# A change to a kernel

A Trainium2 kernel in raw Bass. Each change is traced through the code before it is run; then its result is given, and at the end why.

## The inputs

From the reference program:

~~~python
D_MODEL = 1024
BATCH = 1
SEQ = 256
DEPTH = 1
DEC_BATCH = 8
DEC_SEQ = 1
PAST_LEN = 2048
PAGE_SIZE = 128
N_META = 16
D_POOL = D_MODEL // 2
N_POOL_GROUPS = 4
POOL_GROUP = D_POOL // N_POOL_GROUPS
POOL_WINDOWS = (2, 4, 8, 16)
POOL_BUF = max(POOL_WINDOWS) - 1
D_CONV = D_MODEL // 2
CONV_WIDTH = 3
CONV_BUF = CONV_WIDTH - 1
D_IN_PROJ = D_POOL + 3 * D_CONV + 2 * D_MODEL
N_EXPERTS = 32
TOP_K = 4
D_FF = D_MODEL
SWIGLU_LIMIT = 7.0
SWIGLU_ALPHA = 1.702
MOE_BLOCK = 128
RMS_EPS = 1e-5
kernel_name = 'hybrid_pool_shortconv_moe_step'
_drawn_inputs = setup_inputs
def setup_inputs(seed: int = 0) -> dict:
    key = jax.random.key(seed)
    ks = jax.random.split(key, 24)
    n = jax.random.normal
    f32 = jnp.float32
    return {
        'x_prompt': n(ks[0], (BATCH, SEQ, D_MODEL), f32),
        'x_sample': n(ks[1], (DEC_BATCH, DEC_SEQ, D_MODEL), f32),
        'state_pool': n(ks[2], (DEPTH, DEC_BATCH, POOL_BUF, D_POOL), f32),
        'state_conv': n(ks[3], (DEPTH, DEC_BATCH, CONV_BUF, D_CONV), f32),
        'meta_tokens': n(ks[4], (N_META, D_MODEL), f32),
        'g_mix': 1.0 + 0.01 * n(ks[5], (DEPTH, D_MODEL), f32),
        'w_in': n(ks[6], (DEPTH, D_MODEL, D_IN_PROJ), f32) * D_MODEL ** -0.5,
        'w_pool_grp': n(ks[7], (DEPTH, N_POOL_GROUPS, POOL_GROUP, POOL_GROUP), f32) * POOL_GROUP ** -0.5,
        'pool_scale': 1.0 + 0.02 * n(ks[8], (DEPTH, D_POOL), f32),
        'w_pool_up': n(ks[9], (DEPTH, D_POOL, D_MODEL), f32) * D_POOL ** -0.5,
        'w_conv': n(ks[10], (DEPTH, CONV_WIDTH, D_CONV), f32) * CONV_WIDTH ** -0.5,
        'w_conv_out': n(ks[11], (DEPTH, D_CONV, D_MODEL), f32) * D_CONV ** -0.5,
        'w_o': n(ks[12], (DEPTH, D_MODEL, D_MODEL), f32) * D_MODEL ** -0.5,
        'g_ffn': 1.0 + 0.01 * n(ks[13], (DEPTH, D_MODEL), f32),
        'w_router': n(ks[14], (DEPTH, D_MODEL, N_EXPERTS), f32) * D_MODEL ** -0.5,
        'b_router': 0.01 * n(ks[15], (DEPTH, N_EXPERTS), f32),
        'w_gu': n(ks[16], (DEPTH, N_EXPERTS, D_MODEL, 2 * D_FF), f32) * D_MODEL ** -0.5,
        'b_gu': 0.01 * n(ks[17], (DEPTH, N_EXPERTS, 2 * D_FF), f32),
        'w_down': n(ks[18], (DEPTH, N_EXPERTS, D_FF, D_MODEL), f32) * D_FF ** -0.5,
        'b_down': 0.01 * n(ks[19], (DEPTH, N_EXPERTS, D_MODEL), f32),
        'g_final': 1.0 + 0.01 * n(ks[20], (D_MODEL,), f32),
    }
def setup_inputs(seed=0):
    import zlib
    import numpy as np
    out = dict(_drawn_inputs(seed))
    spreads = {}
    factors = {'b_gu': 8.0, 'b_down': 8.0, 'g_final': 5.868}
    for name, (base, spread) in spreads.items():
        noise = np.random.default_rng([zlib.crc32(name.encode()), seed]).standard_normal(out[name].shape)
        drawn = base * np.exp(spread * noise) if base else spread * noise
        out[name] = __import__('jax').numpy.asarray(drawn.astype(out[name].dtype))
    for name, factor in factors.items():
        out[name] = (out[name] * factor).astype(out[name].dtype)
    return out
~~~

## The kernel

This version passes the check below. Parts that the changes do not touch are left out, as marked.

~~~python
from contextlib import ExitStack
import concourse.bass as bass
from concourse import mybir
ALU = mybir.AluOpType
ACT = mybir.ActivationFunctionType
# ... lines 6 to 11 stand in the diff
D = 1024
KT = D // P
HALF = 512
CH = HALF // P
META, PROMPT, SAMPLE = 16, 256, 8
TOK = PROMPT + SAMPLE
COLS = META + TOK
NT = 3
WINDOWS = (2, 4, 8, 16)
PBUF, CBUF, CW = 15, 2, 3
E, TOPK = 32, 4
SLOTS = 64
# ... lines 24 to 30 stand in the diff
          y_prompt, y_sample, new_pool_prompt, new_conv_prompt, new_pool_sample, new_conv_sample):
    with ExitStack() as ctx:
        def sb(name, shape, dt=F32):
            return ctx.enter_context(nc.sbuf_tensor(name, shape, dt))
        def sem(name):
            return ctx.enter_context(nc.semaphore(name))
# ... lines 37 to 49 stand in the diff
        slot_gate = sb("slot_gate", [P, 1])
        actT = sb("actT", [P, CH, 2, SLOTS])
# ... lines 52 to 58 stand in the diff
        PS = ctx.enter_context(nc.psum_tensor("PS", [P, 8, HALF], F32))
        hgu = work[:, 0:1024]
# ... lines 61 to 63 left out
        tail_u = work[:, 544:1056]
        tail_cv = work[:, 1056:1568]
# ... lines 66 to 72 stand in the diff
        cT = low[:, 3360:4480].rearrange("p (k t) -> p k t", t=COLS)
        bT = low[:, 4480:5536].rearrange("p (k t) -> p k t", t=TOK)
        cvT = low[:, 5536:6656].rearrange("p (k t) -> p k t", t=COLS)
        gatesT = low[:, 6656:10880].rearrange("p (k t) -> p k t", t=TOK)
        pmT = low[:, 10880:11936].rearrange("p (k t) -> p k t", t=TOK)
# ... lines 78 to 102 stand in the diff
        top = route(NT * 8).rearrange("p (t e) -> p t e", e=8)
        topi = route(NT * 8).rearrange("p (t e) -> p t e", e=8)
# ... lines 105 to 108 left out
        hot = route(NT * TOPK * E).rearrange("p (t k e) -> p t k e", k=TOPK, e=E)
        hotg = route(NT * TOPK * E).rearrange("p (t k e) -> p t k e", k=TOPK, e=E)
# ... lines 111 to 117 stand in the diff
        pool_up = gu_ring[:, 0:2, :].rearrange("p s n -> p (s n)").rearrange("p (k n) -> p k n", k=CH)
        conv_out = gu_ring[:, 2:4, :].rearrange("p s n -> p (s n)").rearrange("p (k n) -> p k n", k=CH)
        win_landed = [sem(f"win_landed{s}") for s in range(KT)]
# ... lines 121 to 126 left out
        late_landed = sem("late_landed")
        consts = sem("consts")
        rows_turned = sem("rows_turned")
# ... lines 130 to 136 stand in the diff
        z_kept = sem("z_kept")
        cv_done = sem("cv_done")
# ... lines 139 to 147 left out
        wo_done = sem("wo_done")
        samp_staged = sem("samp_staged")
        resid = sem("resid")
        x2_turned = sem("x2_turned")
        x2_kept = sem("x2_kept")
# ... lines 153 to 158 left out
        gt_kept = sem("gt_kept")
        bd_done = sem("bd_done")
        more_ready = sem("more_ready")
        stored = sem("stored")
        gu_landed = [sem(f"gu_landed{s}") for s in range(2 * KT)]
        down_landed = [sem(f"down_landed{q}") for q in range(CH)]
        gu_used = sem("gu_used")
        down_used = sem("down_used")
        pick_ready = sem("pick_ready")
# ... lines 168 to 184 left out
        act_ready = sem("act_ready")
        high_ready = sem("high_ready")
# ... lines 187 to 192 stand in the diff
        def z_evacuated(pe, n):
            if n < 12:
                pe.wait_ge(z_kept, n + 1)
            elif n < 16:
                pe.wait_ge(cv_done, n - 11)
# ... lines 198 to 200 left out
        def _(sp):
# ... lines 202 to 220 left out
            def load_gu(e, parity, k, dynamic):
                src = w_gu[0, bass.ds(e, 1), k * P:(k + 1) * P, :].rearrange("a p n -> (a p) n") if dynamic \
                    else w_gu[0, e, k * P:(k + 1) * P, :]
                sp.dma_start(gu_ring[:, KT * parity + k, :], src).then_inc(gu_landed[KT * parity + k], 16)
            def load_down(e, q, dynamic):
                src = w_down[0, bass.ds(e, 1), 2 * q * P:(2 * q + 2) * P, :].rearrange("a (k p) n -> p (a k) n", p=P) \
                    if dynamic else w_down[0, e, 2 * q * P:(2 * q + 2) * P, :].rearrange("(k p) n -> p k n", p=P)
                sp.dma_start(down_ring[:, 2 * q:2 * q + 2, :], src).then_inc(down_landed[q], 16)
            for k in (4, 5, 6, 7, 0, 1, 2, 3):
                if k >= 4:
                    sp.wait_ge(z_done, 2 * (8 + k) + 2)
                else:
# ... lines 233 to 243 stand in the diff
                    sp.wait_ge(down_used, 4 * i + (q - 3))
                    load_down(e, q, True)
            def item_gu(i, e, parity):
                for k in range(KT):
                    sp.wait_ge(gu_used, 8 * i + (k - 15))
                    load_gu(e, parity, k, True)
            with sp.Fori(0, E // 2 - 1) as pair:
                i = sp.snap(2 * pair + 1)
                e1 = sp.snap(2 * pair + 2)
                e2 = sp.snap(2 * pair + 3)
                item_gu(i + 1, e1, 0)
# ... lines 255 to 273 stand in the diff
                sp.wait_ge(fin, t + 1)
                sp.dma_start(y_prompt[0, t * P:(t + 1) * P, :], Y[:, t, :]).then_inc(stored, 16)
            sp.wait_ge(fin, 3)
            sp.dma_start(y_sample[:, 0, :], Y[0:SAMPLE, 2, :]).then_inc(stored, 16)
            sp.wait_ge(stored, 16 * 9)
# ... lines 279 to 285 stand in the diff
            pool.wait_ge(consts, 4)
# ... lines 287 to 293 stand in the diff
        def _(act):
            act.dma_start(Y[:, 0, :], x_prompt[0, 0:P, :]).then_inc(x_landed, 16)
            act.dma_start(Y[:, 1, :], x_prompt[0, P:2 * P, :]).then_inc(x_landed, 16)
            act.dma_start(Y[0:SAMPLE, 2, :], x_sample[:, 0, :]).then_inc(x_landed, 16)
            act.dma_start(Y[SAMPLE:SAMPLE + META, 2, :], meta_tokens).then_inc(x_landed, 16)
            def sum_squares(t, rows, squares):
                nc.scalar.activation(squares, Y[rows, t, :], ACT.Square,
                                     accum_out=stat[rows, 0, t:t + 1]).then_inc(squared, 1)
            act.wait_ge(x_landed, 64)
            act.wait_ge(dve, 2)
# ... lines 304 to 310 stand in the diff
            act.dma_start(new_conv_sample[0, :, 0:CBUF - 1, :], state_conv[0, :, 1:CBUF, :]).then_inc(stored, 16)
            for n in range(12):
                dst, cols = ((uT, COLS), (cT, COLS), (bT, TOK))[n // 4]
                act.wait_ge(z_done, n + 1)
                nc.scalar.activation(dst[:, n % 4, :], PS[:, n % 4, 0:cols], ACT.Copy).then_inc(z_kept, 1)
            for n in range(16, 32):
                act.wait_ge(z_done, n + 1)
                nc.scalar.activation(gatesT[:, n - 16, :], PS[:, n % 4, 0:TOK], ACT.Sigmoid).then_inc(z_kept, 1)
                if n == 19:
# ... lines 320 to 322 left out
                    nc.scalar.activation(tail_cv[0:CBUF + SAMPLE, :], PS[0:CBUF + SAMPLE, 6, :],
                                         ACT.Copy).then_inc(tails_kept, 1)
                    act.wait_ge(tails_kept, 2)
                    act.dma_start(new_pool_prompt[0, 0], tail_u[0:PBUF, :]).then_inc(stored, 16)
                    act.dma_start(new_pool_sample[0, :, PBUF - 1, :], tail_u[PBUF:PBUF + SAMPLE, :]
                                  ).then_inc(stored, 16)
                    act.dma_start(new_conv_prompt[0, 0], tail_cv[0:CBUF, :]).then_inc(stored, 16)
                    act.dma_start(new_conv_sample[0, :, CBUF - 1, :], tail_cv[CBUF:CBUF + SAMPLE, :]
                                  ).then_inc(stored, 16)
# ... lines 332 to 367 stand in the diff
            keep_gathered(1)
            act.wait_ge(more_ready, 2)
            more = act.value_load(more_sb[0:1, 0:1], min_val=0, max_val=ROUNDS - 1)
            def back(i):
                act.wait_ge(spread_turned, i + 1)
                nc.scalar.activation(spread[:].rearrange("p t s -> p (t s)"), PS[:, 4, 0:NT * P],
                                     ACT.Copy).then_inc(spread_ready, 1)
                nc.scalar.activation(slot_gate[:], PS[:, 4, NT * P:NT * P + 1], ACT.Copy).then_inc(spread_ready, 1)
# ... lines 376 to 382 left out
            def item(i, first, before=0):
                if not first:
                    sigmoid(before)
                act.wait_ge(gu_used, 8 * i + 8)
                if not first:
                    act.wait_ge(act_ready, before + 1)
                nc.scalar.activation(hgu[:, 0:HALF], PS[:, 0, :], ACT.Copy).then_inc(gate_kept, 1)
                if not first:
                    back(before)
                keep_gathered(i + 2)
                if not first:
                    high(before)
# ... lines 395 to 400 left out
            back(last)
# ... lines 402 to 411 stand in the diff
            pe.wait_ge(consts, 8)
# ... lines 413 to 423 left out
                last = nc.tensor.transpose(PS[:, 7, n * c:n * c + n], conv_rows[:, P * c:P * c + P], ident[0:n, 0:n])
# ... lines 425 to 431 stand in the diff
                    last = nc.tensor.transpose(out, XN1[0:rows, t, P * k:P * k + P], ident[0:rows, 0:rows])
# ... lines 433 to 475 left out
                last.then_inc(branches, 1)
# ... lines 477 to 513 stand in the diff
            last.then_inc(ranks, 1)
            pe.wait_ge(mask_ready, 2)
            for t in range(NT):
                rows = P if t < 2 else SAMPLE
# ... lines 518 to 524 stand in the diff
                                  start=(n == 0), stop=(n == len(parts) - 1))
                last.then_inc(gathered, 1)
            def scatter(t):
                for h in range(2):
                    rows = slice(SLOTS * h, SLOTS * h + SLOTS)
# ... lines 530 to 547 stand in the diff
                if t == 0:
                    pe.wait_ge(low_ready, i + 1)
                pe.wait_ge(added, 3 * i + (t + 3))
                scatter(t)
            def gate_up(i, u, landed, two_before):
                pe.wait_ge(xg_ready, i + 1)
                for k in range(KT):
                    pe.wait_ge(gu_landed[KT * u + k], landed)
# ... lines 556 to 564 left out
            def way_back(i):
# ... lines 566 to 568 left out
                for t in range(NT):
# ... lines 570 to 584 stand in the diff
                pe.wait_ge(gate_kept, i + 1)
# ... lines 586 to 589 left out
                for j in range(CH):
# ... lines 591 to 598 stand in the diff
                gather()
                if before is not None:
# ... lines 601 to 607 stand in the diff
            last, before = more * E + (E - 1), more * E + (E - 2)
# ... lines 609 to 615 stand in the diff
        def _(v):
            tt, ts, stt = nc.vector.tensor_tensor, nc.vector.tensor_scalar, nc.vector.scalar_tensor_tensor
            count = [0]
            def step(ins):
                count[0] += 1
                ins.then_inc(dve, 1)
                v.wait_ge(dve, count[0])
            def mark(ins):
                count[0] += 1
                ins.then_inc(dve, 1)
# ... lines 626 to 632 stand in the diff
                nc.vector.tensor_copy(bias_gu[:, :, b, :, :].rearrange("p e j h -> p h j e"),
                                      PS[:, 5, 256 * b:256 * b + 256].rearrange("p (h j e) -> p h j e", h=2, j=CH)
                                      ).then_inc(rows_kept, 1)
            v.wait_ge(consts, 8)
            nc.vector.tensor_copy(poolT, PS[:, 6, 0:480].rearrange("p (c b r) -> p c b r", c=CH, r=PBUF)
# ... lines 638 to 650 stand in the diff
            v.wait_ge(rows_kept, 1)
            for t in range(NT):
# ... lines 653 to 658 left out
                else:
                    src = PS[:, 4, 0:KT * (SAMPLE + META)].rearrange("p (k t) -> p k t", k=KT)
# ... lines 661 to 667 left out
            for g, w in enumerate(WINDOWS):
                src, span, bufs = uT[:, g, :], 1, [scr_a, scr_b]
                while span < w:
                    dst = bufs[0]
                    lo = 2 * span - 1
                    step(tt(dst[:, lo:end], src[:, lo:end], src[:, lo - span:end - span], ALU.add))
                    src, span, bufs = dst, 2 * span, bufs[::-1]
# ... lines 675 to 700 left out
            for g in range(CH):
                v.wait_ge(grp_done, g + 1)
                ts(paT[:, g, :], PS[:, 4 + g, 0:TOK], params[:, 8 + g:9 + g], None, ALU.mult).then_inc(pa_ready, 1)
            v.wait_ge(z_kept, 28)
            for m in range(KT):
                v.wait_ge(branches, m + 1)
                mark(tt(mT[:, m, :], PS[:, 4 + 2 * (m % 2), 0:TOK], gatesT[:, m, :], ALU.mult))
# ... lines 708 to 719 stand in the diff
            mark(nc.vector.memset(valid[:, 2:3], 0.0))
            for r in range(1, ROUNDS):
# ... lines 722 to 746 stand in the diff
            done()
            tt(ex, top[:, :, 0:TOPK], top[:, :, 0:1].to_broadcast([P, NT, TOPK]), ALU.subtract).then_inc(shifted, 1)
# ... lines 749 to 766 left out
            nc.vector.tensor_reduce(G, hotg.rearrange("p t k e -> p t e k"), AXX, ALU.add).then_inc(mask_ready, 1)
# ... lines 768 to 794 stand in the diff
                                      ).then_inc(back_ready, 1)
                v.wait_ge(back_ready, i + 1)
# ... lines 797 to 812 stand in the diff
                rows = slice(0, P if t < 2 else SAMPLE)
                v.wait_ge(scattered, 3 * i + (t + 1))
                tt(Y[rows, t, :].rearrange("p (h n) -> p h n", h=2), PS[rows, 6:8, :],
                   Y[rows, t, :].rearrange("p (h n) -> p h n", h=2), ALU.add).then_inc(added, 1)
            gate, up = hgu[:, 0:HALF], hgu[:, HALF:2 * HALF]
            def biased(b, e):
                bias = bias_gu[:, e, b, :, :].rearrange("p j h -> p (j h)") if type(e) is int else \
# ... lines 820 to 823 left out
            def swiglu(i, e):
# ... lines 825 to 834 left out
                stt(up, up, 1.0, gate, ALU.add, ALU.mult).then_inc(gu_product, 1)
                v.wait_ge(gu_product, i + 1)
                v.wait_ge(sig_ready, i + 1)
                tt(actT[:].rearrange("p j h s -> p (j h s)"), up, sig, ALU.mult).then_inc(act_ready, 1)
            def low_part(i):
# ... lines 840 to 845 stand in the diff
                if two_before is not None:
                    for t in range(NT):
                        add_rows(two_before, t)
                if before is not None:
                    make_twice(before)
                make_pick(after)
                v.wait_ge(gu_used, 8 * i + 8)
# ... lines 853 to 858 stand in the diff
            item(1, 2, 0)
            with v.Fori(0, more * E + (E - 2)) as m:
                item(m + 2, m + 3, m + 1, (m + 1) % E, m)
            last, before = more * E + (E - 1), more * E + (E - 2)
            make_twice(last)
            swiglu(last, E - 1)
            for t in range(NT):
                add_rows(before, t)
# ... lines 867 to 879 stand in the diff
        'w_pool_up', 'w_conv', 'w_conv_out', 'w_o', 'g_ffn', 'w_router', 'b_router', 'w_gu', 'b_gu', 'w_down', 'b_down',
# ... lines 881 to 900 left out
~~~

## The check

Each version is built for the chip and then run in the instruction-level simulator with its race detector on. The run must end, and the outputs must be finite and agree with the reference within bounds. A version can fail by a data race, a semaphore race, a deadlock, NaN or inf, wrong values, a read of memory that it has not written, or a refusal by the build. The simulator fills memory that was never written with NaN and refuses most reads of bytes that still belong to an earlier tile.

## Change 1, to the kernel above

~~~diff
--- before.py
+++ after.py
@@ -6,6 +6,7 @@
 AXX = mybir.AxisListType.X
 F32 = mybir.dt.float32
 F32R = mybir.dt.float32r
+BF16 = mybir.dt.bfloat16
 I32 = mybir.dt.int32
 U32 = mybir.dt.uint32
 P = 128
@@ -24,7 +25,9 @@
 ROUNDS = -(-TOK // SLOTS)
 ITEMS = ROUNDS * E
 LIMIT, ALPHA, EPS = 7.0, 1.702, 1e-5
-LOW_AT = 32
+PARTS_AT = (0, 32, 64)
+ORDER = (2, 0, 1)
+BD_AT = 32
 NCHUNK = 32
 def build(nc, x_prompt, x_sample, state_pool, state_conv, meta_tokens, g_mix, w_in, w_pool_grp, pool_scale,
           w_pool_up, w_conv, w_conv_out, w_o, g_ffn, w_router, b_router, w_gu, b_gu, w_down, b_down, g_final,
@@ -37,13 +40,13 @@
         gu_ring = sb("gu_ring", [P, 2 * KT, 2 * D])
         down_ring = sb("down_ring", [P, KT, D])
         Y = sb("Y", [P, NT, D])
-        XP = sb("XP", [P, 5, D], F32R)
+        XP = sb("XP", [P, 7, D], BF16)
         work = sb("work", [P, 2112])
         table = sb("table", [P, ITEMS + 2, 2 * NT])
         bias_gu = sb("bias_gu", [P, E, 2, CH, 2])
         ident = sb("ident", [P, P])
         slot_no = sb("slot_no", [P, 2 * SLOTS])
-        pick = sb("pick", [P, NT, SLOTS], F32R)
+        pick = sb("pick", [P, NT, SLOTS], BF16)
         pick_twice = sb("pick_twice", [P, NT, 2 * SLOTS])
         XgT = sb("XgT", [P, KT, SLOTS])
         spread = sb("spread", [P, NT, P], F32R)
@@ -52,7 +55,7 @@
         y_high = sb("y_high", [P, HALF], F32R)
         y_low = sb("y_low", [P, HALF], F32R)
         params = sb("params", [P, 24])
-        cur = sb("cur", [P, 2 * NT])
+        cur = sb("cur", [P, NT])
         cur_back = sb("cur_back", [P, 2 * NT])
         stat = sb("stat", [P, 4, NT])
         more_sb = sb("more_sb", [P, 1], I32)
@@ -66,7 +69,8 @@
         scr_a = work[:, 1568:1840]
         scr_b = work[:, 1840:2112]
         xn2T = work[:, 0:KT * TOK].rearrange("p (k t) -> p k t", t=TOK)
-        g_fin_all = gu_ring[:, 2, 0:D]
+        down_last = gu_ring[:, 0:4, :].rearrange("p s (k n) -> p (s k) n", k=2)
+        g_fin_all = gu_ring[:, 4, 0:D]
         low = gu_ring[:, KT:2 * KT, :].rearrange("p k n -> p (k n)")
         hT = low[:, 0:2240].rearrange("p (k t) -> p k t", t=COLS)
         uT = low[:, 2240:3360].rearrange("p (k t) -> p k t", t=COLS)
@@ -78,25 +82,27 @@
         paT = low[:, 11936:12992].rearrange("p (k t) -> p k t", t=TOK)
         cbT = low[:, 12992:14048].rearrange("p (k t) -> p k t", t=TOK)
         mT = low[:, 14048:16160].rearrange("p (k t) -> p k t", t=TOK)
-        below = low[:, 16160:16288]
+        below = sb("below", [P, P])
         bgu_rows = low[0:E, 6656:8704]
         pool_rows = low[0:SAMPLE * PBUF, 8704:9216]
         conv_rows = low[0:SAMPLE * CBUF, 9216:9728]
         param_rows = low[0:24, 9728:9856]
         grp = low[:, 14048:14560].rearrange("p (g d) -> p g d", g=CH)
         spare = sb("spare", [P, 1])
+        samp_second = sb("samp_second", [SAMPLE, D], BF16)
         XN1 = low[:, 10880:13952].rearrange("p (t n) -> p t n", t=NT)
-        XN2 = low[:, 6656:9728].rearrange("p (t n) -> p t n", t=NT)
         g_ffn_all = low[:, 0:1024]
-        bdown_rows = low[0:E, 1024:2048]
-        wr = low[:, 3360:3616].rearrange("p (k e) -> p k e", e=E)
-        br_all = low[:, 3616:3648]
+        XN2 = low[:, 4416:7488].rearrange("p (t n) -> p t n", t=NT)
         samp_stage = low[0:SAMPLE, 10880:11904]
-        rt = 4480
+        wr = sb("wr", [P, KT, E])
+        br_all = sb("br_all", [P, E])
+        bdown_rows = Y[BD_AT:BD_AT + E, 2, :]
+        GT = work[BD_AT:BD_AT + E, 1536:1536 + TOK]
+        rt = 2240
         def route(n):
             nonlocal rt
             rt += n
-            assert rt <= 6656
+            assert rt <= 4416
             return low[:, rt - n:rt]
         ones = route(P)
         logits = route(NT * E).rearrange("p (t e) -> p t e", e=E)
@@ -111,7 +117,6 @@
         mask = route(NT * E).rearrange("p (t e) -> p t e", e=E)
         G = route(NT * E).rearrange("p (t e) -> p t e", e=E)
         pos1 = route(NT * E).rearrange("p (t e) -> p t e", e=E)
-        GT = route(TOK)
         most = route(1)
         over = route(ROUNDS - 1)
         bounds = route(ROUNDS - 1)
@@ -130,7 +135,12 @@
         rows_kept = sem("rows_kept")
         squared = sem("squared")
         rooted = sem("rooted")
+        meaned = sem("meaned")
         normed = sem("normed")
+        first_part = sem("first_part")
+        first_rest = sem("first_rest")
+        second_part = sem("second_part")
+        third_part = sem("third_part")
         x_turned = sem("x_turned")
         h_ready = sem("h_ready")
         z_done = sem("z_done")
@@ -187,6 +197,7 @@
         low_ready = sem("low_ready")
         scattered = sem("scattered")
         added = sem("added")
+        last_landed = [sem(f"last_landed{q}") for q in range(CH)]
         gfin_landed = sem("gfin_landed")
         fin = sem("fin")
         block = ctx.enter_context(nc.Block())
@@ -233,11 +244,13 @@
                     sp.wait_ge(branches, 8)
                 load_gu(0, 0, k, False)
             sp.wait_ge(wo_done, 5)
+            sp.wait_ge(resid, 3)
+            for k in range(4, KT):
+                load_gu(1, 1, k, False)
             for q in range(CH):
                 load_down(0, q, False)
-            sp.wait_ge(bd_done, NT)
             sp.wait_ge(more_ready, 2)
-            for k in range(KT):
+            for k in range(4):
                 load_gu(1, 1, k, False)
             def item_down(i, e):
                 for q in range(CH):
@@ -255,19 +268,23 @@
                 item_down(i, i)
                 item_gu(i + 2, e2, 1)
                 item_down(i + 1, e1)
-            for q in range(CH):
-                sp.wait_ge(down_used, 4 * (E - 1) + q - 3)
-                load_down(E - 1, q, False)
             more = sp.value_load(more_sb[0:1, 0:1], min_val=0, max_val=ROUNDS - 1)
             with sp.If(more > 0):
-                with sp.Fori(1, more + 1) as r:
+                with sp.Fori(0, more) as r:
                     with sp.Fori(0, E // 2) as pair:
-                        for u in range(2):
-                            eu = sp.snap(2 * pair + u)
-                            i = sp.snap(r * E + eu)
-                            item_gu(i, eu, u)
-                            item_down(i, eu)
+                        e0 = sp.snap(2 * pair)
+                        e1 = sp.snap(2 * pair + 1)
+                        e_before = sp.snap((2 * pair + (E - 1)) % E)
+                        before = sp.snap(r * E + 2 * pair + (E - 1))
+                        item_down(before, e_before)
+                        item_gu(before + 1, e0, 0)
+                        item_down(before + 1, e0)
+                        item_gu(before + 2, e1, 1)
             sp.wait_ge(gu_used, more * (8 * E) + 8 * (E - 1))
+            for q in range(CH):
+                sp.dma_start(down_last[:, 2 * q:2 * q + 2, :],
+                             w_down[0, E - 1, 2 * q * P:(2 * q + 2) * P, :].rearrange("(k p) n -> p k n", p=P)
+                             ).then_inc(last_landed[q], 16)
             sp.dma_start(g_fin_all, g_final.rearrange("(a n) -> a n", a=1).to_broadcast([P, D])
                          ).then_inc(gfin_landed, 16)
             for t in range(2):
@@ -279,7 +296,7 @@
         @block.gpsimd
         def _(pool):
             nc.gpsimd.memset(ident[:], 0.0).then_inc(consts, 1)
-            nc.gpsimd.memset(below, 1.0).then_inc(consts, 1)
+            nc.gpsimd.memset(below[:], 1.0).then_inc(consts, 1)
             nc.gpsimd.memset(table[:], -1.0).then_inc(consts, 1)
             nc.gpsimd.iota(scr_a.bitcast(I32)[:, 0:2 * SLOTS], pattern=[[0, 2], [1, SLOTS]], base=0,
                            channel_multiplier=0).then_inc(consts, 1)
@@ -287,7 +304,7 @@
             nc.gpsimd.memset(table[:, :, NT:2 * NT], 0.0).then_inc(consts, 1)
             nc.gpsimd.affine_select(out=ident[:], in_=ident[:], compare_op=ALU.not_equal, fill=1.0, base=0,
                                     pattern=[[-1, P]], channel_multiplier=1).then_inc(consts, 1)
-            nc.gpsimd.affine_select(out=below, in_=below, compare_op=ALU.is_gt, fill=0.0, base=0,
+            nc.gpsimd.affine_select(out=below[:], in_=below[:], compare_op=ALU.is_gt, fill=0.0, base=0,
                                     pattern=[[1, P]], channel_multiplier=-1).then_inc(consts, 1)
             nc.gpsimd.tensor_copy(slot_no[:], scr_a.bitcast(I32)[:, 0:2 * SLOTS]).then_inc(consts, 1)
         @block.scalar
@@ -304,7 +321,7 @@
             for t in range(NT):
                 rows = slice(0, P if t < 2 else SAMPLE + META)
                 sum_squares(t, rows, XN1[rows, t, :])
-            act.wait_ge(normed, 1)
+            act.wait_ge(meaned, 1)
             nc.scalar.activation(stat[:, 2, :], stat[:, 1, :], ACT.Sqrt).then_inc(rooted, 1)
             act.dma_start(grp, w_pool_grp[0].rearrange("g c d -> c g d")).then_inc(grp_landed, 16)
             act.dma_start(new_pool_sample[0, :, 0:PBUF - 1, :], state_pool[0, :, 1:PBUF, :]).then_inc(stored, 16)
@@ -332,36 +349,46 @@
             act.wait_ge(z_done, 32)
             act.dma_start(g_ffn_all, g_ffn.to_broadcast([P, D])).then_inc(late_landed, 16)
             act.dma_start(bdown_rows, b_down[0]).then_inc(late_landed, 16)
-            act.wait_ge(cv_done, 4)
-            act.dma_start(wr, w_router[0].rearrange("(k p) e -> p k e", p=P)).then_inc(late_landed, 16)
-            act.dma_start(br_all, b_router.to_broadcast([P, E])).then_inc(late_landed, 16)
-            act.wait_ge(wo_done, 5)
+            act.dma_start(wr[:], w_router[0].rearrange("(k p) e -> p k e", p=P)).then_inc(late_landed, 16)
+            act.dma_start(br_all[:], b_router.to_broadcast([P, E])).then_inc(late_landed, 16)
+            act.wait_ge(wo_done, 1)
             for q in range(4):
                 nc.scalar.activation(samp_stage[:, 256 * q:256 * q + 256], PS[32 * q:32 * q + SAMPLE, 4, 0:256],
                                      ACT.Copy).then_inc(samp_staged, 1)
-            for t in range(NT):
-                act.wait_ge(resid, t + 1)
+            def root(n, t, squares):
                 rows = slice(0, P if t < 2 else SAMPLE)
-                sum_squares(t, rows, XN2[rows, t, :])
-            act.wait_ge(normed, 5)
-            nc.scalar.activation(stat[:, 2, :], stat[:, 1, :], ACT.Sqrt).then_inc(rooted, 1)
-            act.wait_ge(stored, 16 * 6)
-            for t in range(NT):
-                act.wait_ge(x2_turned, t + 1)
+                sum_squares(t, rows, squares)
+                act.wait_ge(meaned, n + 1)
+                nc.scalar.activation(stat[:, 2, t:t + 1], stat[:, 1, t:t + 1], ACT.Sqrt).then_inc(rooted, 1)
+            def keep_parts(n, t):
+                act.wait_ge(x2_turned, n + 1)
+                rows = slice(0, P if t < 2 else SAMPLE)
                 if t < 2:
                     for q in range(2):
-                        bank = (5 + 2 * t + q) % 8
                         nc.scalar.activation(xn2T[:, 4 * q:4 * q + 4, P * t:P * t + P],
-                                             PS[:, bank, :].rearrange("p (k t) -> p k t", k=4),
+                                             PS[:, (5 + 2 * t + q) % 8, :].rearrange("p (k t) -> p k t", k=4),
                                              ACT.Copy).then_inc(x2_kept, 1)
                 else:
                     nc.scalar.activation(xn2T[:, :, 2 * P:TOK],
                                          PS[:, 1, 0:KT * SAMPLE].rearrange("p (k t) -> p k t", k=KT),
                                          ACT.Copy).then_inc(x2_kept, 1)
+                dst = [XP[:, t, :], XP[:, 2 + t, :]] if t < 2 else \
+                    [XP[at:at + SAMPLE, 6, :] for at in PARTS_AT[0:2]]
+                nc.scalar.activation(dst[0], XN2[rows, t, :], ACT.Copy).then_inc(first_part, 1)
+                act.wait_ge(first_rest, n + 1)
+                nc.scalar.activation(dst[1], XN2[rows, t, :], ACT.Copy).then_inc(second_part, 1)
+            act.wait_ge(stored, 16 * 6)
+            for n, t in enumerate(ORDER):
+                act.wait_ge(resid, n + 1)
+                root(1 + n, t, XN2[0:P if t < 2 else SAMPLE, t, :])
+                if t == 0:
+                    keep_parts(0, ORDER[0])
+                    keep_parts(1, ORDER[1])
+            keep_parts(2, ORDER[2])
             act.wait_ge(shifted, 1)
             nc.scalar.activation(ex, ex, ACT.Exp).then_inc(exped, 1)
             act.wait_ge(gt_turned, 1)
-            nc.scalar.activation(GT[0:E, :], PS[0:E, 4, 0:TOK], ACT.Copy).then_inc(gt_kept, 1)
+            nc.scalar.activation(GT, PS[0:E, 4, 0:TOK], ACT.Copy).then_inc(gt_kept, 1)
             def keep_gathered(count):
                 act.wait_ge(gathered, count)
                 nc.scalar.activation(XgT[:].rearrange("p k s -> p (k s)"), PS[:, 5, :], ACT.Copy).then_inc(xg_ready, 1)
@@ -402,10 +429,7 @@
             high(last)
             for t in range(NT):
                 act.wait_ge(added, more * (3 * E) + (3 * E + t + 1))
-                rows = slice(0, P if t < 2 else SAMPLE)
-                sum_squares(t, rows, gu_ring[rows, 3 + t, 0:D])
-            act.wait_ge(normed, 9)
-            nc.scalar.activation(stat[:, 2, :], stat[:, 1, :], ACT.Sqrt).then_inc(rooted, 1)
+                root(4 + t, t, gu_ring[0:P if t < 2 else SAMPLE, 5 + t, 0:D])
         @block.tensor
         def _(pe):
             mm = nc.tensor.matmul
@@ -425,7 +449,7 @@
             last.then_inc(rows_turned, 1)
             pe.wait_ge(rows_kept, 1)
             for t in range(NT):
-                pe.wait_ge(normed, 2 + t)
+                pe.wait_ge(normed, 1 + t)
                 rows = P if t < 2 else SAMPLE + META
                 for k in range(KT):
                     out = PS[:, 2 * t + k // 4, P * (k % 4):P * (k % 4) + P] if t < 2 else PS[:, 4, rows * k:rows * k + rows]
@@ -477,37 +501,47 @@
             pe.wait_ge(mixed, 8)
             pe.wait_ge(wo_landed, 16)
             pe.wait_ge(z_kept, 28)
-            for t in range(2):
-                for h in range(2):
-                    for k in range(KT):
-                        last = mm(PS[:, 2 * t + h, :], mT[:, k, P * t:P * t + P],
-                                  down_ring[:, k, HALF * h:HALF * h + HALF], start=(k == 0), stop=(k == KT - 1))
-                    last.then_inc(wo_done, 1)
             for k in range(KT):
                 for q in range(4):
                     last = mm(PS[32 * q:32 * q + SAMPLE, 4, 0:256], mT[:, k, 2 * P:TOK],
                               down_ring[:, k, 256 * q:256 * q + 256], start=(k == 0), stop=(k == KT - 1))
             last.then_inc(wo_done, 1)
-            pe.wait_ge(late_landed, 64)
-            for t in range(NT):
-                pe.wait_ge(normed, 6 + t)
+            def out_project(t, h):
+                for k in range(KT):
+                    last = mm(PS[:, 2 * t + h, :], mT[:, k, P * t:P * t + P],
+                              down_ring[:, k, HALF * h:HALF * h + HALF], start=(k == 0), stop=(k == KT - 1))
+                last.then_inc(wo_done, 1)
+            def turn_rows(n, t):
+                pe.wait_ge(normed, 4 + n)
                 rows = P if t < 2 else SAMPLE
                 for k in range(KT):
                     bank = (5 + 2 * t + k // 4) % 8
                     out = PS[:, bank, P * (k % 4):P * (k % 4) + P] if t < 2 else PS[:, 1, rows * k:rows * k + rows]
                     last = nc.tensor.transpose(out, XN2[0:rows, t, P * k:P * k + P], ident[0:rows, 0:rows])
                 last.then_inc(x2_turned, 1)
-            for t in range(NT):
-                pe.wait_ge(x2_kept, (2, 4, 5)[t])
+            def route_rows(n, t):
+                pe.wait_ge(x2_kept, (1, 3, 5)[n])
                 rows = P if t < 2 else SAMPLE
                 for k in range(KT):
-                    last = mm(PS[0:rows, 2, E * t:E * t + E], xn2T[:, k, P * t:P * t + rows], wr[:, k, :],
+                    last = mm(PS[0:rows, 4, E * t:E * t + E], xn2T[:, k, P * t:P * t + rows], wr[:, k, :],
                               start=(k == 0), stop=(k == KT - 1))
                 last.then_inc(logits_done, 1)
+            out_project(0, 0)
+            out_project(0, 1)
+            out_project(1, 0)
+            pe.wait_ge(resid, 2)
+            turn_rows(0, 2)
+            turn_rows(1, 0)
+            out_project(1, 1)
+            pe.wait_ge(late_landed, 64)
+            route_rows(0, 2)
+            route_rows(1, 0)
+            turn_rows(2, 1)
+            route_rows(2, 1)
             pe.wait_ge(mask_ready, 1)
             for t in range(NT):
                 for s in range(t + 1):
-                    mm(PS[:, 3, E * t:E * t + E], below if s == t else ones, mask[:, s, :],
+                    mm(PS[:, 3, E * t:E * t + E], below[:] if s == t else ones, mask[:, s, :],
                        start=(s == 0), stop=(s == t))
             for s in range(NT):
                 last = mm(PS[:, 3, E * NT:E * NT + E], ones, mask[:, s, :], start=(s == 0), stop=(s == NT - 1))
@@ -518,7 +552,7 @@
                 last = nc.tensor.transpose(PS[0:E, 4, P * t:P * t + rows], G[0:rows, t, :], ident[0:rows, 0:rows])
             last.then_inc(gt_turned, 1)
             def gather():
-                parts = ((0, 0), (2, 0), (1, 1), (3, 1), (4, 2))
+                parts = ((0, 0), (2, 0), (4, 0), (1, 1), (3, 1), (5, 1), (6, 2))
                 for k in range(KT):
                     for n, (part, t) in enumerate(parts):
                         last = mm(PS[:, 5, SLOTS * k:SLOTS * k + SLOTS], XP[:, part, P * k:P * k + P], pick[:, t, :],
@@ -530,18 +564,19 @@
                     mm(PS[:, 6 + h, :], spread[rows, t, :], y_high[rows, :], start=True, stop=False)
                     last = mm(PS[:, 6 + h, :], spread[rows, t, :], y_low[rows, :], start=False, stop=True)
                 last.then_inc(scattered, 1)
+            pe.wait_ge(third_part, NT)
             pe.wait_ge(pick_ready, 1)
             gather()
-            pe.wait_ge(gt_kept, 1)
-            for t in range(NT):
-                rows = P if t < 2 else SAMPLE
-                if t:
-                    pe.wait_ge(added, t)
-                for h in range(2):
-                    last = mm(PS[0:rows, 6 + h, :], GT[0:E, P * t:P * t + rows],
-                              bdown_rows[:, HALF * h:HALF * h + HALF], start=True, stop=True)
-                last.then_inc(bd_done, 1)
-            pe.wait_ge(added, 3)
+            def down_bias():
+                pe.wait_ge(gt_kept, 1)
+                for t in range(NT):
+                    rows = P if t < 2 else SAMPLE
+                    if t:
+                        pe.wait_ge(added, t)
+                    for h in range(2):
+                        last = mm(PS[0:rows, 6 + h, :], GT[:, P * t:P * t + rows],
+                                  bdown_rows[:, HALF * h:HALF * h + HALF], start=True, stop=True)
+                    last.then_inc(bd_done, 1)
             pe.wait_ge(more_ready, 2)
             more = pe.value_load(more_sb[0:1, 0:1], min_val=0, max_val=ROUNDS - 1)
             def scatter_item(i, t):
@@ -570,15 +605,18 @@
                     last = mm(PS[:, 4, NT * P:NT * P + 1], pick_twice[:, t, :], cur_back[:, NT + t:NT + t + 1],
                               start=(t == 0), stop=(t == NT - 1))
                 last.then_inc(spread_turned, 1)
-            def down(i):
+            def down(i, weights=down_ring, landed=None):
                 pe.wait_ge(spread_ready, 2 * i + 2)
                 pe.wait_ge(act_ready, i + 1)
                 for f in range(KT):
                     if f % 2 == 0:
-                        pe.wait_ge(down_landed[f // 2], 16 * i + 16)
+                        if landed:
+                            pe.wait_ge(landed[f // 2], 16)
+                        else:
+                            pe.wait_ge(down_landed[f // 2], 16 * i + 16)
                     for h in range(2):
                         last = mm(PS[SLOTS * h:SLOTS * h + SLOTS, 4, :], actT[:, f % 4, f // 4, :],
-                                  down_ring[:, f, HALF * h:HALF * h + HALF], start=(f == 0), stop=(f == KT - 1))
+                                  weights[:, f, HALF * h:HALF * h + HALF], start=(f == 0), stop=(f == KT - 1))
                     if f % 2:
                         last.then_inc(down_used, 1)
             def turn(i):
@@ -591,8 +629,10 @@
                     last = nc.tensor.transpose(PS[:, 3, P * j:P * j + P], hgu[:, HALF + P * j:HALF + P * j + P],
                                                ident[:])
                 last.then_inc(up_turned, 1)
-            def item(i, u, landed, before=None, two_before=None):
+            def item(i, u, landed, before=None, two_before=None, bias=False):
                 gate_up(i, u, landed, two_before)
+                if bias:
+                    down_bias()
                 if before is not None:
                     way_back(before)
                 pe.wait_ge(pick_ready, i + 2)
@@ -601,7 +641,7 @@
                     down(before)
                 turn(i)
             item(0, 0, 16)
-            item(1, 1, 16, 0)
+            item(1, 1, 16, 0, bias=True)
             with pe.Fori(0, more * (E // 2) + (E // 2 - 1)) as pair:
                 item(2 * pair + 2, 0, 16 * pair + 32, 2 * pair + 1, 2 * pair)
                 item(2 * pair + 3, 1, 16 * pair + 32, 2 * pair + 2, 2 * pair + 1)
@@ -609,7 +649,7 @@
             for t in range(NT):
                 scatter_item(before, t)
             way_back(last)
-            down(last)
+            down(last, down_last, last_landed)
             for t in range(NT):
                 scatter_item(last, t)
         @block.vector
@@ -626,7 +666,7 @@
             def done():
                 v.wait_ge(dve, count[0])
             mark(nc.vector.memset(stat[:], 1.0))
-            mark(nc.vector.memset(XP[:, 4, :].bitcast(F32), 0.0))
+            mark(nc.vector.memset(XP[:, 6, :], 0.0))
             v.wait_ge(rows_turned, 4)
             nc.vector.tensor_copy(params[:], PS[:, 4, 0:24]).then_inc(rows_kept, 1)
             for b in range(2):
@@ -638,13 +678,13 @@
                                   ).then_inc(rows_kept, 1)
             nc.vector.tensor_copy(convT, PS[:, 7, 0:64].rearrange("p (c b r) -> p c b r", c=CH, r=CBUF)
                                   ).then_inc(rows_kept, 1)
-            def rstd(n, base):
-                v.wait_ge(squared, NT * n + NT)
-                done()
-                ts(stat[:, 1, :], stat[:, 0, :], 1.0 / D, EPS, ALU.mult, ALU.add).then_inc(normed, 1)
+            def rstd(n, tiles):
+                ts(stat[:, 1, tiles], stat[:, 0, tiles], 1.0 / D, EPS, ALU.mult, ALU.add).then_inc(meaned, 1)
                 v.wait_ge(rooted, n + 1)
-                step(nc.vector.reciprocal(stat[:, 3, :], stat[:, 2, :]))
-            rstd(0, 0)
+                step(nc.vector.reciprocal(stat[:, 3, tiles], stat[:, 2, tiles]))
+            v.wait_ge(squared, NT)
+            done()
+            rstd(0, slice(0, NT))
             for t in range(NT):
                 rows = slice(0, P if t < 2 else SAMPLE + META)
                 ts(XN1[rows, t, :], Y[rows, t, :], stat[rows, 3, t:t + 1], None, ALU.mult).then_inc(normed, 1)
@@ -708,12 +748,6 @@
                 step(tt(scr_a[:, 0:TOK], PS[:, 5 + 2 * (m % 2), 0:TOK], gatesT[:, KT + m, :], ALU.mult))
                 tt(mT[:, m, :], mT[:, m, :], scr_a[:, 0:TOK], ALU.add).then_inc(mixed, 1)
                 v.wait_ge(mixed, m + 1)
-            for t in range(2):
-                v.wait_ge(wo_done, 2 * t + 2)
-                tt(Y[:, t, :].rearrange("p (h n) -> p h n", h=2), PS[:, 2 * t:2 * t + 2, :],
-                   Y[:, t, :].rearrange("p (h n) -> p h n", h=2), ALU.add).then_inc(resid, 1)
-            v.wait_ge(samp_staged, 4)
-            tt(Y[0:SAMPLE, 2, :], samp_stage, Y[0:SAMPLE, 2, :], ALU.add).then_inc(resid, 1)
             mark(nc.vector.memset(ones, 1.0))
             mark(nc.vector.memset(logits, 0.0))
             mark(nc.vector.memset(valid[:, 0:2], 1.0))
@@ -722,25 +756,44 @@
                 mark(nc.vector.memset(bounds[:, r - 1:r], float(SLOTS * r)))
             done()
             step(nc.vector.memset(valid[0:SAMPLE, 2:3], 1.0))
-            rstd(1, 3)
-            v.wait_ge(late_landed, 64)
-            for t in range(NT):
+            def residual(n, t):
                 rows = slice(0, P if t < 2 else SAMPLE)
+                if t < 2:
+                    v.wait_ge(wo_done, 2 * t + 3)
+                    tt(Y[:, t, :].rearrange("p (h n) -> p h n", h=2), PS[:, 2 * t:2 * t + 2, :],
+                       Y[:, t, :].rearrange("p (h n) -> p h n", h=2), ALU.add).then_inc(resid, 1)
+                else:
+                    v.wait_ge(samp_staged, 4)
+                    tt(Y[rows, 2, :], samp_stage, Y[rows, 2, :], ALU.add).then_inc(resid, 1)
+                v.wait_ge(squared, NT + n + 1)
+                rstd(1 + n, slice(t, t + 1))
                 stt(XN2[rows, t, :], Y[rows, t, :], stat[rows, 3, t:t + 1], g_ffn_all[rows, :], ALU.mult,
                     ALU.mult).then_inc(normed, 1)
-            v.wait_ge(normed, 8)
-            for t in range(2):
-                mark(nc.vector.tensor_copy(XP[:, t, :], XN2[:, t, :]))
-            mark(nc.vector.tensor_copy(XP[0:SAMPLE, 4, :], XN2[0:SAMPLE, 2, :]))
-            done()
-            for t in range(2):
-                mark(tt(XP[:, 2 + t, :], XN2[:, t, :], XP[:, t, :].bitcast(F32), ALU.subtract))
-            mark(tt(XP[LOW_AT:LOW_AT + SAMPLE, 4, :], XN2[0:SAMPLE, 2, :], XP[0:SAMPLE, 4, :].bitcast(F32),
-                    ALU.subtract))
+            def rest_parts(n, t):
+                rows = slice(0, P if t < 2 else SAMPLE)
+                src = [XP[:, t, :], XP[:, 2 + t, :], XP[:, 4 + t, :]] if t < 2 else \
+                    [XP[at:at + SAMPLE, 6, :] for at in PARTS_AT]
+                v.wait_ge(first_part, n + 1)
+                if t < 2:
+                    tt(XN2[rows, t, :], XN2[rows, t, :], src[0], ALU.subtract).then_inc(first_rest, 1)
+                    v.wait_ge(second_part, n + 1)
+                    tt(src[2], XN2[rows, t, :], src[1], ALU.subtract).then_inc(third_part, 1)
+                else:
+                    tt(XN2[rows, t, :], XN2[rows, t, :], src[0], ALU.subtract).then_inc(first_rest, 1)
+                    v.wait_ge(second_part, n + 1)
+                    step(nc.vector.tensor_copy(samp_second[:], src[1]))
+                    tt(src[2], XN2[rows, t, :], samp_second[:], ALU.subtract).then_inc(third_part, 1)
+            v.wait_ge(late_landed, 64)
+            residual(0, 2)
+            residual(1, 0)
+            rest_parts(0, 2)
+            rest_parts(1, 0)
+            residual(2, 1)
+            rest_parts(2, 1)
             v.wait_ge(logits_done, NT)
             for t in range(NT):
                 rows = slice(0, P if t < 2 else SAMPLE)
-                mark(tt(logits[rows, t, :], PS[rows, 2, E * t:E * t + E], br_all[rows, :], ALU.add))
+                mark(tt(logits[rows, t, :], PS[rows, 4, E * t:E * t + E], br_all[rows, :], ALU.add))
             done()
             for t in range(NT):
                 mark(nc.vector.max(top[:, t, :], logits[:, t, :]))
@@ -768,27 +821,22 @@
             v.wait_ge(mask_ready, 2)
             v.wait_ge(ranks, 1)
             step(stt(pos1, PS[:, 3, 0:NT * E].rearrange("p (t e) -> p t e", e=E), 1.0, mask, ALU.add, ALU.mult))
-            for r in range(ROUNDS):
-                mark(ts(table[:, E * r:E * r + E, 0:NT].rearrange("p e t -> p t e"), pos1, -1.0 - SLOTS * r, None,
+            def fill_slots(r):
+                step(ts(table[:, E * r:E * r + E, 0:NT].rearrange("p e t -> p t e"), pos1, -1.0 - SLOTS * r, None,
                         ALU.add))
-                for t in range(NT):
-                    rows = slice(0, P if t < 2 else SAMPLE)
-                    mark(nc.vector.tensor_copy(table[rows, E * r:E * r + E, NT + t], G[rows, t, :]))
-            done()
-            step(nc.vector.tensor_copy(table[LOW_AT:LOW_AT + SAMPLE, :, NT - 1], table[0:SAMPLE, :, NT - 1]))
-            step(nc.vector.tensor_reduce(most, PS[:, 3, NT * E:NT * E + E], AXX, ALU.max))
-            step(tt(over, bounds, most.to_broadcast([P, ROUNDS - 1]), ALU.is_lt))
-            step(nc.vector.tensor_reduce(most, over, AXX, ALU.add))
-            nc.vector.tensor_copy(more_sb[:], most).then_inc(more_ready, 1)
+                for at in PARTS_AT[1:]:
+                    mark(nc.vector.tensor_copy(table[at:at + SAMPLE, E * r:E * r + E, NT - 1],
+                                               table[0:SAMPLE, E * r:E * r + E, NT - 1]))
+                done()
             def make_pick(i):
-                nc.vector.tensor_copy(cur[:], table[:, i, :] if type(i) is int else
-                                      table[:, bass.ds(i, 1), :].rearrange("p a t -> p (a t)")
+                nc.vector.tensor_copy(cur[:], table[:, i, 0:NT] if type(i) is int else
+                                      table[:, bass.ds(i, 1), 0:NT].rearrange("p a t -> p (a t)")
                                       ).then_inc(cur_ready, 1)
                 v.wait_ge(cur_ready, i + 1)
                 if type(i) is not int or i > 0:
                     v.wait_ge(gathered, i)
                 tt(pick[:], slot_no[:, 0:SLOTS].unsqueeze(1).to_broadcast([P, NT, SLOTS]),
-                   cur[:, 0:NT].unsqueeze(2).to_broadcast([P, NT, SLOTS]), ALU.is_equal).then_inc(pick_ready, 1)
+                   cur[:].unsqueeze(2).to_broadcast([P, NT, SLOTS]), ALU.is_equal).then_inc(pick_ready, 1)
             def make_twice(i):
                 nc.vector.tensor_copy(cur_back[:], table[:, i, :] if type(i) is int else
                                       table[:, bass.ds(i, 1), :].rearrange("p a t -> p (a t)")
@@ -797,16 +845,21 @@
                 tt(pick_twice[:], slot_no[:].unsqueeze(1).to_broadcast([P, NT, 2 * SLOTS]),
                    cur_back[:, 0:NT].unsqueeze(2).to_broadcast([P, NT, 2 * SLOTS]), ALU.is_equal
                    ).then_inc(twice_ready, 1)
+            fill_slots(0)
             make_pick(0)
-            for t in range(NT):
-                rows = slice(0, P if t < 2 else SAMPLE)
-                v.wait_ge(bd_done, t + 1)
-                tt(Y[rows, t, :].rearrange("p (h n) -> p h n", h=2), PS[rows, 6:8, :],
-                   Y[rows, t, :].rearrange("p (h n) -> p h n", h=2), ALU.add).then_inc(added, 1)
-            v.wait_ge(added, 3)
+            for r in range(ROUNDS):
+                if r:
+                    fill_slots(r)
+                for t in range(NT):
+                    rows = slice(0, P if t < 2 else SAMPLE)
+                    mark(nc.vector.tensor_copy(table[rows, E * r:E * r + E, NT + t], G[rows, t, :]))
+            done()
+            step(nc.vector.tensor_reduce(most, PS[:, 3, NT * E:NT * E + E], AXX, ALU.max))
+            step(tt(over, bounds, most.to_broadcast([P, ROUNDS - 1]), ALU.is_lt))
+            step(nc.vector.tensor_reduce(most, over, AXX, ALU.add))
+            nc.vector.tensor_copy(more_sb[:], most).then_inc(more_ready, 1)
             v.wait_ge(gt_kept, 1)
             v.wait_ge(more_ready, 1)
-            v.wait_ge(pick_ready, 1)
             more = v.value_load(more_sb[0:1, 0:1], min_val=0, max_val=ROUNDS - 1)
             nc.vector.memset(spare[:], 0.0).then_inc(more_ready, 1)
             def add_rows(i, t):
@@ -840,6 +893,11 @@
                 v.wait_ge(high_ready, i + 1)
                 stt(y_low[:], PS[:, 4, :], slot_gate[:], y_high[:].bitcast(F32), ALU.mult,
                     ALU.subtract).then_inc(low_ready, 1)
+            def add_bias(t):
+                rows = slice(0, P if t < 2 else SAMPLE)
+                v.wait_ge(bd_done, t + 1)
+                tt(Y[rows, t, :].rearrange("p (h n) -> p h n", h=2), PS[rows, 6:8, :],
+                   Y[rows, t, :].rearrange("p (h n) -> p h n", h=2), ALU.add).then_inc(added, 1)
             def item(i, after, before=None, e_before=0, two_before=None):
                 if before is not None:
                     swiglu(before, e_before)
@@ -853,6 +911,9 @@
                 if before is not None:
                     v.wait_ge(act_ready, before + 1)
                 nc.vector.tensor_copy(up, PS[:, 1, :]).then_inc(up_kept, 1)
+                if type(i) is int and i == 1:
+                    for t in range(NT):
+                        add_bias(t)
                 if before is not None:
                     low_part(before)
             item(0, 1)
@@ -867,13 +928,11 @@
             low_part(last)
             for t in range(NT):
                 add_rows(last, t)
-            v.wait_ge(squared, 9)
-            ts(stat[:, 1, :], stat[:, 0, :], 1.0 / D, EPS, ALU.mult, ALU.add).then_inc(normed, 1)
-            v.wait_ge(rooted, 3)
-            step(nc.vector.reciprocal(stat[:, 3, :], stat[:, 2, :]))
             v.wait_ge(gfin_landed, 16)
             for t in range(NT):
                 rows = slice(0, P if t < 2 else SAMPLE)
+                v.wait_ge(squared, 2 * NT + t + 1)
+                rstd(4 + t, slice(t, t + 1))
                 stt(Y[rows, t, :], Y[rows, t, :], stat[rows, 3, t:t + 1], g_fin_all[rows, :], ALU.mult,
                     ALU.mult).then_inc(fin, 1)
 _INS = ['x_prompt', 'x_sample', 'state_pool', 'state_conv', 'meta_tokens', 'g_mix', 'w_in', 'w_pool_grp', 'pool_scale',
~~~

### Trace

1. Hunks in order, no judgement.
 - BF16 is added. `LOW_AT` becomes `PARTS_AT`, `ORDER` and `BD_AT`. `XP` is `[P,7,D]` BF16, `pick` is BF16, `cur` is NT wide.
 - `down_last` is gu_ring 0:4 and `g_fin_all` is slot 4. `below`, `wr`, `br_all` and `samp_second` get their own buffers. XN2 moves to low 4416:7488, route to 2240:4416, `bdown_rows` to Y[32:64,2], GT to work[32:64,1536:1800].
 - Semaphores `meaned`, `first_part`, `first_rest`, `second_part`, `third_part` and `last_landed` are added.
 - SP: expert 1 loads split, the down ring runs one item behind, and the last down weights go to `down_last`.
 - ACT: roots per tile, splits, final squares in gu_ring 5..7.
 - PE: sample projection first, logits in bank 4, seven-part gather, `down_bias` inside item 1.
 - DVE: `residual`, `rest_parts`, `fill_slots`, `add_bias`, final rstd per tile.

2. Space. XP goes from 20480 to 14336 B per partition, pick from 768 to 384, cur loses 12: 6540 B freed. Added are below 512, wr 1024, br_all 128, samp_second 2048: 3712 B. The total falls. Route loses 264 columns in an unchanged 2176-column window. Closed.

3. Norm counts. `rstd(0)` makes meaned 1. `root(1+n)` waits `meaned, n+2`, and `rstd(1+n)` raises it to n+2 after `squared, NT+n+1`. The final pass uses root/rstd 4+t, with squared 7..9 and meaned 5..7. Normed is now 1..3 for XN1 and 4..6 for XN2, matching PE `1 + t` and `4 + n`. Rows 8.. of the tile 2 statistics were set by the memset or the first pass, so Sqrt reads written values.

4. Output projection banks. The sample makes wo_done 1 in bank 4; (0,0),(0,1),(1,0),(1,1) make 2..5. `residual` waits 2t+3: 3 and 5, correct. `turn_rows(0,2)` writes bank 1, which the tile 0 residual reads; PE waited `resid, 2`, which is tile 0. Could `route_rows` in bank 4 meet ACT's `samp_stage` read? Resid 1 required `samp_staged, 4`, so no. `turn_rows(2,1)` writes banks 7 and 0; bank 0 was also freed by resid 2. Logit groups in bank 4 are each completed before the next `start`, so cleared bits harm nothing.

5. Does the four-way handshake cycle? ACT runs root t=2, root t=0, keep_parts(0), keep_parts(1), root t=1, keep_parts(2). DVE runs residual 2, residual 0, rest 2, rest 0, residual 1, rest 1. keep_parts(0) needs x2_turned 1, which needs resid 2 and normed 4; DVE supplies both before rest_parts(0). PE then does out_project(1,1), so wo_done 5 serves residual(2,1). x2_kept reaches 1, 3, 5 in PE's order. No cycle.

6. XN2 is overwritten with its remainder while PE may be transposing it? DVE waits `first_part, n+1`, and ACT issues that only after `x2_turned, n+1`. ACT reads the remainder after `first_rest`. DVE reads its own result after `second_part`, which lies behind first_rest, so the same-engine read-after-write has a semaphore. The sample's second part sits at partition 32; `samp_second` brings it to 0 with a `step`, so the last subtract has both inputs in quadrant 0.

7. Gather. Parts 0,2,4 pair with t=0; 1,3,5 with t=1; 6 with t=2. XP[:,6] is zeroed on all rows first. Table column NT-1 is copied to 32:40 and 64:72; other rows past 8 hold -1-64r, no slot. Three BF16 parts carry about fp32's mantissa, and pick's 0/1 is exact. In the way back, the repeated rows meet gate values of 0 (`memset(table[:, :, NT:2*NT], 0.0)`), and only Y rows 0:8 are added. PE waits `third_part, NT` before the first gather.

8. Overlays in low. Expert 1 k=4..7 overwrites low 8192:16384 after `wo_done, 5` and `resid, 3`. mT was consumed by wo_done 5, samp_stage by resid 1, gatesT by mixed. XN2 ends at 7488, below 8192. k=0..3 overwrite 0:8192 after `more_ready, 2`, raised by DVE after ranks, table copies and `gt_kept`; XN2's last reader is before the logits. Route now covers uT and cT, whose visible consumers precede the memsets.

9. GT in work. xn2T is work[:,0:2112] and overlaps it, but GT is written after gt_turned, behind mask_ready and logits_done. hgu ends at 1024. `sig` is in left-out lines; it has 512 columns. Its placement is not printed, so nothing shows an overlap. Operands GT and bdown_rows both start at partition 32. Y rows 32:64 of tile 2 are outside the 24 loaded rows and outside the 8 added rows.

10. `down_bias` in item 1. PE: gate_up(1), then bias tile t waiting `added, t`. DVE item 1: swiglu(0), make_twice(0), make_pick(2) needing gathered 2 (given in PE item(0) before turn(0)), gu_used 16, the up copy, add_bias. ACT's `back(0)` waits spread_turned 1, after down_bias, but DVE needs only sig_ready from before that. No cycle. The first scatter waits added 3. way_back(0) writes bank 4 after gt_kept, which down_bias waits.

11. `v.wait_ge(pick_ready, 1)` is removed: could make_pick(1) overwrite `cur` before pick 0 read it? Later DVE instructions are waited in `done()` and `more_ready, 1`. The Trainium skill gives VectorE a strict FIFO queue, so these waits cover the earlier read. The race model could in principle be stricter, but the waits lie between.

12. Rank read. `most` reads bank 3 later now; PE's next bank 3 write is turn(0), behind `more_ready, 2`. Closed. The table rows read by make_pick(0) come from fill_slots(0), ended by `done()`.

13. SP ring. Pairs 0..14 load down 1..30 and gate-up to 31. With more=1, r=0 pair=0: before=31, e_before=31%32=31, gu 32, down 32, gu 33. Pair 15: before=61, e_before=29, down 61, gu 62, down 62, gu 63. Item 63 uses down_last. `item_down(before)` waits for the previous down, done in PE item(before), whose gate-up is already loaded. With more=4 the same arithmetic ends at item 159.

14. down_last goes in after gu_used = more*256+248, all uses up to last-1; the last item is odd and reads slots 8..15. Slots 0:4 weights, 4 g_final, 5..7 squares are disjoint. "p s (k n) -> p (s k) n" gives 8 rows of 1024. Each landed semaphore gets one DMA and is waited at 16.

15. No fault found. The riskiest accesses are the GT overlay in work, closed by the logits_done chain but with `sig` unprinted, and the in-place XN2 split, closed by `first_part` after `x2_turned`. Forecast: the version passes.

Verdict before the run: it passes the check (chance of passing: 82 in 100).

### Result

The version passed the check.

## Why change 1 passed

A near version read memory that it had not written, or went out of bounds:

~~~text
RuntimeError: Attempt to read data for sbuf tensor XP (id: 9) accessed memory that's partially uninitialized
~~~

From that version to this one:

~~~diff
--- before.py
+++ after.py
@@ -667,5 +667,5 @@
                 v.wait_ge(dve, count[0])
             mark(nc.vector.memset(stat[:], 1.0))
-            mark(nc.vector.memset(XP[:, 4, :].bitcast(F32), 0.0))
+            mark(nc.vector.memset(XP[:, 6, :], 0.0))
             v.wait_ge(rows_turned, 4)
             nc.vector.tensor_copy(params[:], PS[:, 4, 0:24]).then_inc(rows_kept, 1)
~~~

The fragile place is the small tile's slot in `XP`. The gather contracts over all 128 partitions: `XP[:, part, P * k:P * k + P]` with part 6 in `(6, 2)`. Only `XP[at:at + SAMPLE, 6, :]` for `PARTS_AT` is filled with data, 24 rows (0:8, 32:40, 64:72). The other 104 rows have one printed writer, `nc.vector.memset(XP[:, 6, :], 0.0)`. ACT's first writes into slot 6 come after its `act.wait_ge(dve, 2)`, so the zeros cannot land on top of the parts.

The near version cleared `XP[:, 4, :].bitcast(F32)`. Slot 4 now holds tile 0's third part and is fully overwritten, so that clear protected nothing, and slot 6 kept 104 unwritten rows. The message names `XP` and "partially uninitialized". It does not name the reading instruction, which is likely the gather matmul with part 6. The zero rows of `pick` would not help: the operand itself is read on every partition, and NaN times zero is NaN.

The deciding rule, that every byte of a matmul's input operand must have been written, comes from the check's text and the message. On a chip those rows would hold leftover bits, harmful if any are NaN or inf (not run).

The trace in hindsight. The forecast was right. Step 7 decided it: "XP[:,6] is zeroed on all rows first" is the line that the near version lacked, and the step also shows that unused rows match no slot. Step 9 rested on a left-out line for the placement of `sig`. Step 11 rested the rewrite of `cur` by `make_pick(1)` without the `pick_ready` wait on the other waits that lie between. The pass bears out both for the simulator's checker only, not for the chip. Step 15 ranked other accesses as the riskiest and left slot 6 out.

To carry over. When a buffer that packs short tiles is given more slots, check that the clear moves to the slot now holding the short tile, since a full-partition matmul reads every row of it whatever the selecting operand holds.
